# A change to a kernel

A Trainium2 kernel in raw Bass. Each change is traced through the code before it is run; then its result is given, and at the end why.

## The inputs

From the reference program:

~~~python
D_MODEL = 2048
BATCH = 1
SEQ = 256
DEPTH = 1
DEC_BATCH = 8
DEC_SEQ = 8
PAST_LEN = 2048
PAGE_SIZE = 128
N_HEADS = 16
HEAD_DIM = 64
N_KV = 4
GROUP = N_HEADS // N_KV
CMP_LEN = 32
CMP_STRIDE = 16
SEL_BLOCK = 64
SEL_TOP = 16
WINDOW = 512
Q_CHUNK = 64
WIN_QBLK = 128
SSM_WIDTH = D_MODEL // 2
SSM_GROUP = 16
SSM_NGROUPS = SSM_WIDTH // SSM_GROUP
SSM_STATE = 64
D_FF = ((-(-8 * D_MODEL // 3)) + 255) // 256 * 256
Q_COLS = N_HEADS * HEAD_DIM
KV_COLS = N_KV * HEAD_DIM
IN_COLS = Q_COLS + 6 * KV_COLS + 3 * N_HEADS + SSM_WIDTH + 2 * D_MODEL
EPS = 1e-6
NEG = -1e30
FORCE_SCORE = 1e4
kernel_name = 'nsa_s5_gated_hybrid_step'
~~~

The reference program's inputs, by name, type and shape:

~~~text
x_prompt: float32 [1, 256, 2048]
x_sample: float32 [8, 8, 2048]
cache_kv: float32 [1, 160, 128, 4, 4, 64]
state_win: float32 [1, 8, 512, 2, 4, 64]
state_ssm_re: float32 [1, 8, 64, 64]
state_ssm_im: float32 [1, 8, 64, 64]
page_table: int32 [8, 16]
g_mix: float32 [1, 2048]
w_in: float32 [1, 2048, 7728]
w_cmp_pe: float32 [1, 2, 32, 64]
w_cmp_pool: float32 [1, 2, 32]
w_cmp_phi: float32 [1, 2, 64, 64]
w_attn_out: float32 [1, 1024, 2048]
ssm_lam_re: float32 [1, 64, 64]
ssm_lam_im: float32 [1, 64, 64]
ssm_log_dt: float32 [1, 64]
ssm_b_re: float32 [1, 64, 64, 16]
ssm_b_im: float32 [1, 64, 64, 16]
ssm_c_re: float32 [1, 64, 16, 64]
ssm_c_im: float32 [1, 64, 16, 64]
ssm_d: float32 [1, 1024]
w_glu: float32 [1, 1024, 4096]
w_out: float32 [1, 2048, 2048]
g_ffn: float32 [1, 2048]
w_gate: float32 [1, 2048, 5632]
w_up: float32 [1, 2048, 5632]
w_down: float32 [1, 5632, 2048]
g_final: float32 [2048]
~~~

## The kernel

This version passes the check below. Parts that the changes do not touch are left out, as marked.

~~~python
from contextlib import ExitStack, contextmanager
import numpy as np
import concourse.bass as bass
from concourse import mybir
F32 = mybir.dt.float32
F32R = mybir.dt.float32r
I32 = mybir.dt.int32
ALU = mybir.AluOpType
ACT = mybir.ActivationFunctionType
AX_X = mybir.AxisListType.X
P = 128
DM = 2048
SEQ = 256
NB, NQ = 8, 8
NT = SEQ + NB * NQ
KT = DM // P
NH, HD, NKV, GRP = 16, 64, 4, 4
PAST, PAGE = 2048, 128
NPG = PAST // PAGE
WIN = 512
NG, NS, CH = 64, 64, 16
# ... lines 22 to 24 left out
L = 8
NCH = NT // L
NPC = SEQ // L
GH = NG // 2
EPS = 1e-6
BIG = 1e30
FORCED = 1e4
NC_P = 15
# ... lines 33 to 39 left out
def slope(h):
    return float(2.0 ** (-8.0 * (h + 1) / NH))
# ... lines 42 to 51 left out
    bias, valid = [], []
    for qt in range(2):
# ... lines 54 to 65 left out
    for br in range(3):
# ... lines 67 to 75 left out
    at, cols = {}, 0
    for name, a in parts.items():
        at[name] = (cols, cols + a.shape[1])
# ... lines 79 to 90 left out
_, CAT = small_constants()
CW = max(b for _, b in CAT.values())
def build(nc, ins, outs):
# ... lines 94 to 98 left out
    with ExitStack() as ctx:
        def sb(name, shape, dt=F32):
            return ctx.enter_context(nc.sbuf_tensor(name, shape, dt))
        sems, blocks, used = {}, [0], []
        lasting = ("raw_landed", "hi_ready", "split_ready", "tile_full", "bank_free", "stored", "y_stored", "x_spilled", "half_early", "sg_out", "early_")
        def S(name):
            if name not in sems:
                sems[name] = nc.alloc_semaphore(name if name.startswith(lasting) else f"{name}_{blocks[0]}")
            return sems[name]
# ... lines 108 to 114 left out
        PS = [ctx.enter_context(nc.psum_tensor(f"bank{i}", [P, 512], F32)) for i in range(8)]
        ctx.enter_context(nc.allow_non_contiguous_dma(reason="small parameter tables"))
        cst = sb("cst", [P, CW])
        ones = sb("ones", [P, P])
        xT = sb("xT", [P, KT, NT])
        oT = sb("oT", [P, 8, NT])
        ysT = sb("ysT", [P, 8, NT])
        gcol = sb("gcol", [P, 48])
        gN = sb("gN", [P, 2, 48])
# ... lines 124 to 129 left out
        rstd = sb("rstd", [P, NT])
# ... lines 131 to 136 left out
        place = {}
# ... lines 138 to 145 left out
            place["arena"] = stack.enter_context(nc.sbuf_tensor(name, [P, size], F32))
        def C(name, rows=P):
            a, b = CAT[name]
            return cst[0:rows, a:b]
        def scratch(region=None, size=None):
            if region is None:
                region, size = place["arena"][:, :], place["size"]
            at = [0]
            def take(width):
                a = at[0]
                at[0] += width
                assert at[0] <= size, at[0]
                return region[:, a:a + width]
            return take
        ident = C("ident")
# ... lines 161 to 172 left out
        def load_tile(eng, job, i, s, slot_queue=None):
# ... lines 174 to 220 left out
        def follow(eng, jobs, split, reads, ahead=False):
# ... lines 222 to 238 left out
        def follow_flat(eng, jobs, split, reads, begun=0):
# ... lines 240 to 266 left out
        with ExitStack() as alias:
            early = alias.enter_context(nc.sbuf_tensor("early", [P, 2 * KT * NT], F32))
        actr = kept.enter_context(nc.sbuf_tensor("actr", [P, 2, KT, NT], F32R))
        kvT = kept.enter_context(nc.sbuf_tensor("kvT", [P, 12, NT], F32))
        qT = kept.enter_context(nc.sbuf_tensor("qT", [P, 8, NT], F32))
        uT = oT
        UTa_flat = ysT[:, :, :].rearrange("p k n -> p (k n)")
        with ExitStack() as alias:
# ... lines 275 to 280 stand in the diff
        take = scratch()
# ... lines 282 to 290 left out
        TOK = [P, P, NT - 2 * P]
# ... lines 292 to 315 left out
        gates = Gates(0, MG_S5, early="_s")
# ... lines 317 to 557 left out
        halves_w.enter_context(nc.sbuf_tensor("half_raw_place", [P, 3 * 8 * P], F32))
# ... lines 559 to 627 left out
        inner.enter_context(nc.sbuf_tensor("state_par_place", [P, 2560], F32))
# ... lines 629 to 632 left out
        take = scratch()
# ... lines 634 to 646 left out
        PK = take(2 * 9 * GH).rearrange("p (r k g) -> p r k g", r=2, k=9)
        NPI = take(9 * GH).rearrange("p (k g) -> p k g", k=9)
        NPR = take(9 * GH).rearrange("p (k g) -> p k g", k=9)
        RK = take(2 * GH * L).rearrange("p (r g s) -> p r g s", r=2, g=GH)
# ... lines 651 to 658 left out
        EB = [take_ys(256).rearrange("p (r s c) -> p r s c", r=2, s=L) for _ in range(4)]
# ... lines 660 to 890 left out
                def link(ins):
                    order[0] += 1
                    ins.then_inc(S("s5_order"), 1)
                    dve.wait_ge(S("s5_order"), order[0])
# ... lines 895 to 1044 left out
        inner = phase.enter_context(ExitStack())
        open_arena(inner, "arena2b")
        take = scratch(mid[:, :], 8192)
        kvp = take(3 * 1536).rearrange("p (t n) -> p t n", t=3)
        Sb = [take(4 * SEQ).rearrange("p (h k) -> p h k", h=4) for _ in range(2)]
        Pc = take(512).rearrange("p (h c) -> p h c", h=NH)
# ... lines 1051 to 1057 stand in the diff
        Gp = take(4 * 32).rearrange("p (a c) -> p a c", a=4)
        Gr = take(2 * P).rearrange("p (g n c) -> p g n c", g=2, n=4)
        kcT = take(32).rearrange("p (g c) -> p g c", g=2)
# ... lines 1061 to 1067 stand in the diff
        EARLY_AT = 4
        QP, RQ = 4, 4
        NQUAD = NPG // QP
        EARLY = 2 * QP
        x_flat, ys_flat = (buf[:, :, :].rearrange("p k n -> p (k n)") for buf in (xT, ysT))
# ... lines 1073 to 1078 stand in the diff
            b, q, j = n // NPG, n // QP % NQUAD, n % QP
            n = b * NPG + j * NQUAD + q
            at = sp.value_load(ptab[0:1, n:n + 1], min_val=0, max_val=n_pool - 1)
            sp.dma_start(dst, page_rows[bass.ds(at, 1), :, :].rearrange("o t n -> (o t) n")).then_inc(S(landed), 16)
# ... lines 1083 to 1087 left out
        with program() as block:
            @block.sync
            def _(sp):
# ... lines 1091 to 1093 left out
                for t in range(2):
                    sp.dma_start(kvr_prompt[0, 0, t * P:(t + 1) * P].rearrange("t a g d -> t (a g d)"),
                                 kvp[:, t, 0:1024]).then_inc(S("kv_stored"), 16)
                    sp.dma_start(win_prompt[0, 0, t * P:(t + 1) * P].rearrange("t a g d -> t (a g d)"),
                                 kvp[:, t, 1024:1536]).then_inc(S("kv_stored"), 16)
                sp.dma_start(kvr_sample[0].rearrange("b t a g d -> (b t) (a g d)"), kvp[0:64, 2, 0:1024]).then_inc(S("kv_stored"), 16)
                for b in range(NB):
# ... lines 1101 to 1107 stand in the diff
                        sp.wait_ge(S("ptab_landed"), 16)
                        sp.wait_ge(S("w_used"), gates.n)
                        for n in range(EARLY):
                            q, j = n // QP, n % QP
                            load_page(sp, early[:, ((1 - q) * QP + j) * 1024:((1 - q) * QP + j + 1) * 1024], n, f"early_quad{q}")
                        sp.dma_start(early[:, 8192:10240], kbias[:, 0:PAST]).then_inc(S("early_bias"), 16)
                        sp.wait_ge(S("kv_stored"), 13 * 16)
# ... lines 1115 to 1119 left out
            def _(pool):
# ... lines 1121 to 1123 left out
                nc.gpsimd.tensor_copy(ks[:, 0:2, :], kvT[:, 4:6, SEQ:NT]).then_inc(S("qs_ready"), 1)
                nc.gpsimd.tensor_copy(ks[:, 2:4, :], kvT[:, 8:10, SEQ:NT]).then_inc(S("qs_ready"), 1)
# ... lines 1126 to 1129 left out
                nc.gpsimd.tensor_tensor(pw[:, :, 32:39], poolw[:, :, 0, 0:7], poolw[:, :, 1, 1:8], ALU.add)
                for b in range(NB):
                    for g in range(2):
                        nc.gpsimd.tensor_tensor(qst[b][:, g, :].rearrange("p (h n q) -> p h n q", h=2, n=4),
# ... lines 1134 to 1139 stand in the diff
                act.dma_start(sg_dram[:, MG_S5 - 1, :], sgb[1]).then_inc(S("sg_out1"), 16)
                for b in range(2):
                    act.wait_ge(S(f"y_stored{b}"), 32 * (NPART // 2))
                for n, (t, c) in enumerate(kv_turns):
                    if n % 2:
                        act.wait_ge(S("turn_full"), n + 1)
                        nc.scalar.copy(kvp[0:TOK[t], t, c * 512:(c + 1) * 512], PS[4 + n % 4][0:TOK[t], :]).then_inc(S("turned_act"), 1)
# ... lines 1147 to 1163 left out
                for n in range(NW + 1):
                    if n < NW:
                        KE = P * (work[n][0] + 1)
                        for h in range(4):
                            if h % 2 == 0:
                                act.wait_ge(S("pmax_ready"), 2 * n + h // 2 + 1)
                            ins = nc.scalar.activation(Sb[n % 2][:, h, 0:KE], Sb[n % 2][:, h, 0:KE], ACT.Exp,
                                                       bias=nmx[:, n, h:h + 1], accum_out=rs[:, n, h:h + 1])
# ... lines 1172 to 1185 left out
            def _(pe):
# ... lines 1187 to 1234 left out
                for n in range(NW + 2):
                    if n < NW:
                        qt, br, g = work[n]
                        KE = P * (qt + 1)
# ... lines 1239 to 1248 left out
                    if 1 <= n <= NW:
                        m = n - 1
                        qt = work[m][0]
# ... lines 1252 to 1254 left out
                        for kb in range(qt + 1):
                            for h in range(4):
                                tr = nc.tensor.transpose(PS[4 + kb][:, h * P:(h + 1) * P], Sb[m % 2][:, h, kb * P:(kb + 1) * P], ident)
                        tr.then_inc(S("pt_full"), 1)
                    if n >= 2:
                        m = n - 2
                        qt, br, g = work[m]
                        pe.wait_ge(S("pt_copied"), m + 1)
                        if m >= 2:
                            pe.wait_ge(S("o_done"), m - 1)
                        for h in range(4):
                            for kb in range(qt + 1):
                                mm = pe.matmul(PS[6 + m % 2][:, h * 64:(h + 1) * 64], PTs[m % 2][:, kb, h, :],
                                               kvp[:, kb, (768 if br == 0 else 1280) + g * 64:(768 if br == 0 else 1280) + (g + 1) * 64],
# ... lines 1269 to 1279 stand in the diff
                V = nc.vector
                dve.wait_ge(S("sg_out1"), 16 * ((MG_S5 - 1) // 2))
                V.tensor_tensor(sgb[1], PS[1][:, 0:NT], rstd[:, :], ALU.mult).then_inc(S("last_gate_read"), 1)
                order = [0]
                def link(ins):
                    order[0] += 1
                    ins.then_inc(S("p_order"), 1)
                    dve.wait_ge(S("p_order"), order[0])
# ... lines 1288 to 1307 left out
                for n in range(4):
                    ins = V.tensor_copy(Vbd[n * 32:(n + 1) * 32, :, n, :], PS[7][n * 32:(n + 1) * 32, 64:320].rearrange("p (g d) -> p g d", g=4))
                ins.then_inc(S("pcv_copied"), 1)
                D()
                for qt in range(2):
                    dve.wait_ge(S("pcs_full"), qt + 1)
                    bias = C("biascp")[:, qt * 240:(qt + 1) * 240].rearrange("p (h c) -> p h c", h=NH)
                    valid = C("validcp")[:, qt * NC_P:(qt + 1) * NC_P].unsqueeze(1).broadcast_to([P, NH, NC_P])
                    for par in range(2):
                        for g in (par, par + 2):
                            hs = slice(4 * g, 4 * g + 4)
                            ins = V.tensor_tensor(Sc[:, hs, :], PS[(6, 2)[par]][:, :].rearrange("p (h c) -> p h c", h=NH)[:, hs, 0:NC_P],
# ... lines 1320 to 1326 left out
                    dve.wait_ge(S("pc_exp"), qt + 1)
                    link(V.tensor_reduce(cs_, Sc, AX_X, ALU.add))
                    V.tensor_tensor(Pc[:, :, 0:NC_P], Sc, valid, ALU.mult).then_inc(S("pc_ready"), 1)
                    D()
                    link(V.reciprocal(cs_, cs_))
                    if qt:
                        dve.wait_ge(S("pco_done"), qt)
# ... lines 1334 to 1340 stand in the diff
                dve.wait_ge(S("pco_done"), 2)
                for n in range(NW + 2):
                    if n < NW:
                        qt, br, g = work[n]
                        KE = P * (qt + 1)
                        if n >= 2:
                            dve.wait_ge(S("pt_full"), n - 1)
                        for pair in range(2):
                            dve.wait_ge(S("s_full"), 2 * n + pair + 1)
                            for h in (2 * pair, 2 * pair + 1):
                                ins = V.scalar_tensor_tensor(out=Sb[n % 2][:, h, 0:KE], in0=C("distp")[:, SEQ - KE:SEQ], scalar=-slope(4 * g + h),
# ... lines 1352 to 1357 left out
                    if n >= 2:
                        m = n - 2
                        qt, br, g = work[m]
                        dve.wait_ge(S("o_full"), m + 1)
                        dve.wait_ge(S("p_ready"), m + 1)
                        link(V.reciprocal(rs[:, m, :], rs[:, m, :]))
# ... lines 1364 to 1376 stand in the diff
                used.clear()
        phase.close()
        kept.close()
        last = phase.enter_context(ExitStack())
        open_arena(last, "arena3")
# ... lines 1382 to 1388 stand in the diff
            quad[q] = take(QP * 1024).rearrange("p (j n) -> p j n", j=QP)
# ... lines 1390 to 1394 left out
        pageA = [quad[n // QP][:, n % QP, :] for n in range(RP)]
# ... lines 1396 to 1400 left out
        PT2 = [take(512) for _ in range(2)]
        Ss = [take(PAST + NQ) for _ in range(2)] + [Ss2]
        Sws = [take(WIN + NQ) for _ in range(2)]
# ... lines 1404 to 1411 left out
        plS = take_ys(4 * P).rearrange("p (a c) -> p a c", a=4)
# ... lines 1413 to 1421 stand in the diff
        actr = phase.enter_context(nc.sbuf_tensor("act2", [P, 2, KT, NT], F32R))
        open_weights(phase, "w2")
        with ExitStack() as alias:
            hF = alias.enter_context(nc.sbuf_tensor("hxF", [P, 2 * KT * NT], F32))
        hx = phase.enter_context(nc.sbuf_tensor("hx", [P, 2, KT, NT], F32R))
        open_arena(phase, "arena4")
        take = scratch()
# ... lines 1429 to 1431 left out
        take_c = scratch(cst[:, spare[0]:spare[1]], spare[1] - spare[0])
# ... lines 1433 to 1447 left out
        LAST = FC - 1
# ... lines 1449 to 1470 stand in the diff
            @block.sync
            def _(sp):
                def load_quad(b, q):
                    at = b * NQUAD + q
                    if at >= RQ:
                        sp.wait_ge(S("pool_full"), at - RQ + 1)
# ... lines 1477 to 1483 stand in the diff
                def load_window_keys(m):
                    sp.wait_ge(S("turned"), TURN["window", m - 2, 1] + 1)
# ... lines 1486 to 1567 left out
            def _(pe):
                def turn_bank(*key):
                    n = TURN[key]
                    if n >= 2:
                        pe.wait_ge(S("turn_copied"), n - 1)
                    return PS[6 + n % 2]
                def score_bank(*key):
                    n = SCORE[key]
                    if n >= 2:
                        pe.wait_ge(S("score_read"), n - 1)
                    return PS[2 + n % 2]
                def turn_and_pool(b, q):
                    for pair in range(2):
                        bank = turn_bank("keys", b, 2 * q + pair)
                        for j in range(2):
                            n = (b * NQUAD + q) * QP + 2 * pair + j
                            page_wait(pe, n)
                            for g in range(2):
                                tr = nc.tensor.transpose(bank[:, (2 * j + g) * P:(2 * j + g + 1) * P],
# ... lines 1587 to 1601 left out
                def turn_pooled(b):
                    bank = turn_bank("pooled", b, 0)
                    pe.wait_ge(S("pooled_kept"), b + 1)
# ... lines 1605 to 1610 stand in the diff
                    for g in range(2):
                        mm = pe.matmul(bank[g * 64:(g + 1) * 64, :], qst[b][:, g, :], KTc[q % 2][:, g, :], start=True, stop=True)
                    mm.then_inc(S("score_full"), 1)
                def turn_p(k, n):
                    bank = turn_bank("p", k, n)
                    pe.wait_ge(S("p_ready"), 2 * k + (1 if n < 4 else 2))
                    if n < 5:
                        for j in range(4):
                            src = Ss[k % 3][:, (4 * n + j) * P:(4 * n + j + 1) * P] if n < 4 else Sws[k % 2][:, j * P:(j + 1) * P]
                            tr = nc.tensor.transpose(bank[:, j * P:(j + 1) * P], src, ident)
                    else:
                        nc.tensor.transpose(bank[0:NQ, 0:P], Ss[k % 3][:, PAST:PAST + NQ], ident)
                        tr = nc.tensor.transpose(bank[0:NQ, P:2 * P], Sws[k % 2][:, WIN:WIN + NQ], ident)
                    tr.then_inc(S("turned"), 1)
                def times_v(m, k):
                    pe.wait_ge(S("turn_copied"), TURN["p", m, k] + 1)
                    if k == 4 and m >= 2:
                        pe.wait_ge(S(f"wv_landed{m % 2}"), 48 * (m // 2))
                    if k == 0:
# ... lines 1630 to 1635 stand in the diff
                            for g in range(NKV):
                                r = slice(32 * g, 32 * (g + 1))
                                if k < 5:
                                    w = PT2[k % 2][:, j * P + 32 * g:j * P + 32 * (g + 1)]
# ... lines 1640 to 1699 left out
                def turn_y(n):
# ... lines 1701 to 1703 left out
                    bank = turn_bank("y", 0, n)
                    for j in range(4):
                        tr = nc.tensor.transpose(bank[:, j * P:j * P + TOK[t]], yn[0:TOK[t], t, (4 * c + j) * P:(4 * c + j + 1) * P],
                                                 ident[0:TOK[t], 0:TOK[t]])
                    tr.then_inc(S("turned"), 1)
# ... lines 1709 to 1723 stand in the diff
                        times_v(k, 0)
                    if m is not None:
                        turn_recent(m)
                    scores(f, 1)
                    if m is not None:
                        turn_pc(m)
                    if k is not None:
                        turn_p(k, 2)
# ... lines 1732 to 1738 stand in the diff
                        turn_p(k, 3)
                        times_v(k, 2)
                    if with_y:
# ... lines 1742 to 1745 left out
                    if m is not None:
                        group_sum(m)
                    if k is not None:
                        turn_p(k, 4)
# ... lines 1750 to 1763 stand in the diff
                        times_v(k, 5)
# ... lines 1765 to 1833 left out
                def turn_rows(n):
# ... lines 1835 to 1837 left out
                    for t in range(3):
                        for j in range(4):
                            tr = nc.tensor.transpose(PS[4 + t][0:TOK[t], j * P:(j + 1) * P], xr[:, 4 * n + j, t * P:t * P + TOK[t]], ident)
# ... lines 1841 to 1851 left out
            def _(act):
                def turned(*key):
                    n = TURN[key]
                    act.wait_ge(S("turned"), n + 1)
                    return PS[6 + n % 2]
                def copy_keys(b, q):
                    for u in range(2):
                        bank = turned("keys", b, 2 * q + u)
                        if u == 0 and b * NQUAD + q >= 2:
                            act.wait_ge(S("score_full"), SCORE["keys", b - (q < 2), (q - 2) % NQUAD] + 1)
                        nc.scalar.copy(KTc[q % 2][:, :, u * 256:(u + 1) * 256].rearrange("p g (t k) -> p t g k", t=2),
                                       bank[:, :].rearrange("p (t g k) -> p t g k", t=2, g=2)).then_inc(S("turn_copied"), 1)
                def copy_p(k, n):
# ... lines 1865 to 1875 stand in the diff
                        act.wait_ge(S("cv_full"), m)
                    for v in range(2):
                        ins = nc.scalar.activation(plS[:, 2 * v:2 * v + 2, :], bank[:, 256 * v:256 * (v + 1)].rearrange("p (a c) -> p a c", a=2),
                                                   ACT.Gelu_apprx_tanh, bias=pec[:, v:v + 1])
                    ins.then_inc(S("turn_copied"), 1)
                def copy_od(k):
                    act.wait_ge(S("odT_full"), k + 1)
                    for h in range(2):
                        ins = nc.scalar.copy(oT[h * 64:(h + 1) * 64, :, k * NQ + SEQ:k * NQ + SEQ + NQ],
# ... lines 1885 to 1908 left out
                def gelu_y(n):
                    c, t = n // 3, n % 3
                    bank = turned("y", 0, n)
                    if n == 0:
                        act.wait_ge(S("v_kept"), NQUAD * (NB - 1) + 2)
                    part = (slice(None), slice(4 * c, 4 * c + 4), slice(t * P, t * P + TOK[t]))
                    A.activation(y_raw[part], bank[:, :].rearrange("p (j n) -> p j n", j=4)[:, :, 0:TOK[t]],
                                 ACT.Gelu_apprx_tanh).then_inc(S("turn_copied"), 1)
                    act.wait_ge(S("turn_copied"), TURN["y", 0, n] + 1)
                    A.copy(y_hi[part], y_raw[part]).then_inc(S("y_rounded"), 1)
# ... lines 1919 to 1932 stand in the diff
                    if m is not None:
                        compressed_exp(m)
                    if k is not None:
                        exp_recent(k)
                    if m is not None:
                        copy_recent(m)
# ... lines 1939 to 1945 stand in the diff
                        gelu_y(0)
                        gelu_y(1)
                    if k is not None:
# ... lines 1949 to 1960 stand in the diff
                        gelu_y(5)
                def glu_round(n):
                    round_tile(act, job_glu, n // 2, n % 2)
                def gate_sigmoid(c):
                    act.wait_ge(S(f"sgb_back{c}"), 16)
                    A.activation(gb[c % 3], gb[c % 3], ACT.Sigmoid).then_inc(S("sgb_ready"), 1)
                def during_glu(i, s):
# ... lines 1968 to 1972 left out
                        act.wait_ge(S("m_ready"), t - 1)
# ... lines 1974 to 1979 stand in the diff
                        branch_sigmoid(t - 13)
                def round_m(t):
                    act.wait_ge(S("m_ready"), KT + t + 1)
                    A.copy(actr[:, 0, t, :], xT[:, t, :]).then_inc(S("m_rounded"), 1)
                def branch_sigmoid(c):
                    act.wait_ge(S(f"sga_back{c}"), 16)
                    A.activation(ga[:, 4 * c:4 * c + 4, :], ga[:, 4 * c:4 * c + 4, :], ACT.Sigmoid).then_inc(S("sga_ready"), 1)
# ... lines 1987 to 2081 left out
            def _(dve):
                V = nc.vector
                order = [0]
                def link(ins):
                    order[0] += 1
                    ins.then_inc(S("s_order"), 1)
                    dve.wait_ge(S("s_order"), order[0])
                def scored(*key):
                    n = SCORE[key]
                    dve.wait_ge(S("score_full"), n + 1)
                    return PS[2 + n % 2]
                def keep_pooled(b):
                    dve.wait_ge(S("pool_full"), NQUAD * (b + 1))
# ... lines 2095 to 2106 stand in the diff
                    link(V.tensor_tensor(Pcs, PS[4][:, 0:NC_S], C("biascs"), ALU.add))
                    V.tensor_reduce(mx3[:, 0:1], Pcs, AX_X, ALU.max, negate=True).then_inc(S("cmax_ready"), 1)
                def compressed_scale(m):
                    rs3 = rs3s[m % 2]
                    dve.wait_ge(S("cexp_ready"), m + 1)
                    link(V.reciprocal(rs3[:, 0:1], rs3[:, 0:1]))
# ... lines 2113 to 2119 left out
                    V.tensor_tensor(Sws[m % 2][:, 0:WIN], bank[:, :], kbw[:, NQ:NQ + WIN], ALU.add).then_inc(S("score_read"), 1)
                    bank = scored("new", m, 0)
                    V.tensor_tensor(Ss[m % 3][:, PAST:PAST + NQ], bank[:, 0:NQ], kbw[:, 0:NQ], ALU.add)
                    V.tensor_tensor(Sws[m % 2][:, WIN:WIN + NQ], bank[:, NQ:2 * NQ], kbw[:, NQ + WIN:], ALU.add).then_inc(S("score_read"), 1)
# ... lines 2124 to 2168 left out
                    V.tensor_tensor(y_lo[part], y_raw[part], y_hi[part].bitcast(F32), ALU.subtract).then_inc(S("y_split"), 1)
# ... lines 2170 to 2186 stand in the diff
                    if with_y:
                        rest_y(0)
                        rest_y(1)
                    if m is not None and not with_y:
                        maxima(m)
                    keep_scores(f, 3)
                    if with_y:
                        rest_y(2)
                        rest_y(3)
                        dve.wait_ge(S("v_kept"), NQUAD * NB)
# ... lines 2197 to 2330 left out
def kernel(**inputs):
# ... lines 2332 to 2334 left out
    arrays, ins, outs = {}, [], []
# ... lines 2336 to 2341 left out
        ins.append(ap[0] if name in _MATRICES else ap)
    for i, shape in enumerate(_OUTS):
        outs.append(nc.dram_tensor(f"out_{i}_dram", shape, F32, kind="ExternalOutput").ap())
# ... lines 2345 to 2347 left out
~~~

## The check

Each version is built for the chip and then run in the instruction-level simulator with its race detector on. The run must end, and the outputs must be finite and agree with the reference within bounds. A version can fail by a data race, a semaphore race, a deadlock, NaN or inf, wrong values, a read of memory that it has not written, or a refusal by the build. The simulator fills memory that was never written with NaN and refuses most reads of bytes that still belong to an earlier tile.

## Change 1, to the kernel above

~~~diff
--- before.py
+++ after.py
@@ -275,6 +275,9 @@
             alias.enter_context(nc.sbuf_tensor("w1_place", [P, 6 * KT * P], F32))
             raw3 = [alias.enter_context(nc.sbuf_tensor(f"half_raw{r}", [P, 8 * P], F32)) for r in range(3)]
             state_par = alias.enter_context(nc.sbuf_tensor("state_par", [P, 2560], F32))
+        with ExitStack() as alias:
+            alias.enter_context(nc.sbuf_tensor("unit_place", [P, 3840], F32))
+            unit_in = alias.enter_context(nc.sbuf_tensor("unit_in", [P, 2056], F32))
         phase = ExitStack()
         open_weights(phase, "w1")
         open_arena(phase, "arena1")
@@ -1051,7 +1054,8 @@
         PcT = take(512)
         take = scratch()
         PTs = [take(4 * SEQ).rearrange("p (b h q) -> p b h q", b=2, h=4) for _ in range(2)]
-        oacc = take(2 * 1024).rearrange("p (t h d) -> p t h d", t=2, h=NH)
+        top2b = place["size"]
+        oacc = [place["arena"][:, top2b - 1024 * (t + 1):top2b - 1024 * t].rearrange("p (h d) -> p h d", h=NH) for t in range(2)]
         ot = [take(256).rearrange("p (h d) -> p h d", h=4) for _ in range(2)]
         nmx, rs, wgt = (take(64).rearrange("p (n h) -> p n h", h=4) for _ in range(3))
         pl = take(2 * 2 * 16).rearrange("p (a c) -> p a c", a=4)
@@ -1061,7 +1065,8 @@
         Vbd = take(4 * 256).rearrange("p (g n d) -> p g n d", g=4, n=4)
         cm, cs_, cw = (take(NH) for _ in range(3))
         Sc = take(NH * NC_P).rearrange("p (h c) -> p h c", h=NH)
-        work = [(qt, br, g) for qt in range(2) for br in range(2) for g in range(NKV)]
+        take(2048)
+        work = [(1, br, g) for br in range(2) for g in range(NKV)]
         NW = len(work)
         kv_turns = [(t, c) for t in range(3) for c in (0, 1, 2)]
         gates = gates_p
@@ -1073,6 +1078,11 @@
         qst = [ys_flat[:, b * 128:(b + 1) * 128].rearrange("p (g r) -> p g r", g=2) for b in range(NB)]
         wns = [x_flat[:, v * 2048:(v + 1) * 2048].rearrange("p (t n) -> p t n", t=4) for v in range(2)]
         vnews = [x_flat[:, 4096 + v * 512:4096 + (v + 1) * 512].rearrange("p (a n) -> p a n", a=2) for v in range(2)]
+        units = [(br, g) for br in range(2) for g in range(NKV)]
+        NU = len(units)
+        u_q = unit_in[:, 0:1024].rearrange("p (h q) -> p h q", h=8)
+        u_k = [unit_in[:, 1280 + 512 * br:1536 + 512 * br].rearrange("p (c k) -> p c k", c=2) for br in range(2)]
+        u_v = [kvp[:, 0, 768 + 512 * br:1024 + 512 * br] for br in range(2)]
         n_pool = cache_kv.shape[1]
         page_rows = cache_kv[0].rearrange("n t a g d -> n t (a g d)")
         def load_page(sp, dst, n, landed):
@@ -1101,7 +1111,7 @@
                     sp.dma_start(win_sample[0, b, WIN - NQ:WIN].rearrange("t a g d -> t (a g d)"),
                                  kvp[b * NQ:(b + 1) * NQ, 2, 1024:1536]).then_inc(S("kv_stored"), 16)
                 for b in range(NB):
-                    sp.wait_ge(S("o_full"), 2 * b + 1)
+                    sp.wait_ge(S("o_full"), b + 1)
                     sp.dma_start(win_sample[0, b, 0:WIN - NQ].rearrange("t a g d -> t (a g d)"),
                                  state_win[0, b, NQ:WIN].rearrange("t a g d -> t (a g d)")).then_inc(S("stored"), 16)
                     if b == EARLY_AT:
@@ -1134,6 +1144,12 @@
                                                 qT[:, 4 * g:4 * g + 4, SEQ + b * NQ:SEQ + (b + 1) * NQ].unsqueeze(1).broadcast_to([P, 2, 4, NQ]),
                                                 C("half").unsqueeze(2).unsqueeze(3).broadcast_to([P, 2, 4, NQ]), ALU.mult).then_inc(S("queries_staged"), 1)
                 pool.wait_ge(S("queries_staged"), 2 * NB)
+                pool.wait_ge(S("kv_stored"), 13 * 16)
+                pool.wait_ge(S("w_used"), gates.n)
+                nc.gpsimd.tensor_copy(u_q, qT[:, :, 0:P]).then_inc(S("unit_staged"), 1)
+                for br in range(2):
+                    nc.gpsimd.tensor_copy(u_k[br], kvT[:, 4 + 4 * br:6 + 4 * br, 0:P]).then_inc(S("unit_staged"), 1)
+                pool.wait_ge(S("unit_staged"), 3)
             @block.scalar
             def _(act):
                 act.wait_ge(S("last_gate_read"), 1)
@@ -1269,11 +1285,10 @@
                                                start=kb == 0, stop=kb == qt)
                         mm.then_inc(S("o_full"), 1)
                 pe.wait_ge(S("o_done"), NW)
-                for n in range(4):
-                    t, c = n // 2, n % 2
+                for c in range(2):
                     for j in range(4):
-                        tr = nc.tensor.transpose(PS[2 + n][:, j * P:(j + 1) * P],
-                                                 oacc[:, t, 2 * (4 * c + j):2 * (4 * c + j) + 2, :].rearrange("p h d -> p (h d)"), ident)
+                        tr = nc.tensor.transpose(PS[2 + c][:, j * P:(j + 1) * P],
+                                                 oacc[1][:, 2 * (4 * c + j):2 * (4 * c + j) + 2, :].rearrange("p h d -> p (h d)"), ident)
                     tr.then_inc(S("ot_full"), 1)
             @block.vector
             def _(dve):
@@ -1334,7 +1349,7 @@
                     link(V.tensor_tensor(cw, cs_, gN[:, qt, 0:NH], ALU.mult))
                     dve.wait_ge(S("pco_full"), qt + 1)
                     for b in range(2):
-                        ins = V.tensor_tensor(oacc[:, qt, 8 * b:8 * b + 8, :], PS[4 + b][:, :].rearrange("p (h d) -> p h d", h=8),
+                        ins = V.tensor_tensor(oacc[qt][:, 8 * b:8 * b + 8, :], PS[4 + b][:, :].rearrange("p (h d) -> p h d", h=8),
                                               cw[:, 8 * b:8 * b + 8].unsqueeze(2).broadcast_to([P, 8, 64]), ALU.mult)
                     ins.then_inc(S("pco_done"), 1)
                 D()
@@ -1364,13 +1379,12 @@
                         link(V.tensor_tensor(wgt[:, m, :], rs[:, m, :], gN[:, qt, (br + 1) * NH + 4 * g:(br + 1) * NH + 4 * g + 4], ALU.mult))
                         link(V.tensor_tensor(ot[m % 2], PS[6 + m % 2][:, 0:256].rearrange("p (h d) -> p h d", h=4),
                                              wgt[:, m, :].unsqueeze(2).broadcast_to([P, 4, 64]), ALU.mult))
-                        V.tensor_tensor(oacc[:, qt, 4 * g:4 * g + 4, :], oacc[:, qt, 4 * g:4 * g + 4, :], ot[m % 2], ALU.add).then_inc(S("o_done"), 1)
+                        V.tensor_tensor(oacc[qt][:, 4 * g:4 * g + 4, :], oacc[qt][:, 4 * g:4 * g + 4, :], ot[m % 2], ALU.add).then_inc(S("o_done"), 1)
                 gate_out(dve, gates, gates.n // 2 - 1)
-                for n in range(4):
-                    t, c = n // 2, n % 2
-                    dve.wait_ge(S("ot_full"), n + 1)
-                    V.tensor_copy(oT[:, 4 * c:4 * c + 4, t * P:(t + 1) * P], PS[2 + n][:, :].rearrange("p (j q) -> p j q", j=4)).then_inc(S("ot_ready"), 1)
-                dve.wait_ge(S("ot_ready"), 4)
+                for c in range(2):
+                    dve.wait_ge(S("ot_full"), c + 1)
+                    V.tensor_copy(oT[:, 4 * c:4 * c + 4, P:2 * P], PS[2 + c][:, :].rearrange("p (j q) -> p j q", j=4)).then_inc(S("ot_ready"), 1)
+                dve.wait_ge(S("ot_ready"), 2)
             @block.gpsimd
             def _(pool):
                 nc.clear_and_free_semaphores(used)
@@ -1382,7 +1396,10 @@
         take = scratch()
         take_ys = scratch(ys_flat, 8 * NT)
         spare = (CAT["distp"][0], CAT["validcp"][1])
-        take_c = scratch(cst[:, spare[0]:spare[1]], spare[1] - spare[0])
+        take_c = scratch(cst[:, CAT["biascp"][0]:spare[1]], spare[1] - CAT["biascp"][0])
+        take_g = scratch(cst[:, CAT["gatesel"][0]:CAT["gatesel"][1]], CAT["gatesel"][1] - CAT["gatesel"][0])
+        dist0 = C("distp")[:, P:2 * P]
+        oacc0 = oacc[0]
         RP = RQ * QP
         quad = [None] * RQ
         for q in (1, 0):
@@ -1413,9 +1430,14 @@
         vcs = take(256)
         kcs = take_c(2 * P).rearrange("p (g c) -> p g c", g=2)
         Pcs = take_c(NC_S)
-        pcT = take_c(P)
-        ods = [take_from(P).rearrange("p (u d) -> p u d", u=2) for take_from in (take, take_c)]
+        pcT = C("distp")[:, 0:P]
+        ods = [take_g(P).rearrange("p (u d) -> p u d", u=2) for _ in range(2)]
         imp0, imp1, msk = (take_c(NBLK) for _ in range(3))
+        take(1024)
+        u_s = [PT2[v].rearrange("p (h k) -> p h k", h=4) for v in range(2)]
+        u_t = Sws[1][:, 0:512]
+        u_o = rstd[:, 0:256].rearrange("p (h d) -> p h d", h=4)
+        u_max, u_sum, u_wgt = (take_g(4 * NU).rearrange("p (n h) -> p n h", h=4) for _ in range(3))
         last.close()
         with ExitStack() as alias:
             aF = alias.enter_context(nc.sbuf_tensor("actF", [P, 2 * KT * NT], F32))
@@ -1449,22 +1471,31 @@
         def page_wait(eng, n):
             loads = n // RP + (n % RP >= EARLY)
             if loads:
-                eng.wait_ge(S(f"page_landed{n % RP}"), 16 * loads)
+                eng.wait_ge(S(f"page_landed{n % RP // 2}"), 32 * loads)
             else:
                 eng.wait_ge(S(f"early_quad{n // QP}"), 16 * QP)
         TURN, SCORE = {}, {}
-        turns_of = {"keys": 2, "window": 2, "p": 1, "y": 1, "pooled": 1}
+        turns_of = {"keys": 2, "window": 2, "p": 1, "y": 1, "pooled": 1, "u": 1, "o": 1}
+        def turned_before(t, q):
+            return NQUAD * t + q - 1 if t < 2 and (t or q) else None
+        def scored_before(t, q):
+            n = NQUAD * t + q
+            return ((0, 1) if n == 0 else (n + 1,)) if t < 2 and n + 1 < NU else ()
         for t in range(NB + 2):
             f, m, k = (b if 0 <= b < NB else None for b in (t, t - 1, t - 2))
             y = 0 if t == NB - 1 else None
-            order = (("keys", f, 0), ("keys", f, 1), ("p", k, 0), ("p", k, 1), ("window", m, 0), ("p", k, 2), ("keys", f, 2),
-                     ("p", k, 3), ("y", y, 0), ("y", y, 1), ("p", k, 4), ("y", y, 2), ("keys", f, 3), ("y", y, 3), ("p", k, 5),
-                     ("pooled", f, 0), ("y", y, 4), ("y", y, 5))
+            o = 0 if t == 2 else None
+            order = (("u", turned_before(t, 0), 0), ("keys", f, 0), ("u", turned_before(t, 1), 0), ("keys", f, 1), ("o", o, 0), ("o", o, 1),
+                     ("p", k, 0), ("p", k, 1), ("window", m, 0), ("p", k, 2), ("u", turned_before(t, 2), 0), ("keys", f, 2),
+                     ("p", k, 3), ("y", y, 0), ("y", y, 1), ("p", k, 4), ("y", y, 2), ("u", turned_before(t, 3), 0), ("keys", f, 3),
+                     ("y", y, 3), ("p", k, 5), ("u", NU - 1 if t == 1 else None, 0), ("pooled", f, 0), ("y", y, 4), ("y", y, 5))
             for key in order if t < NB else (("window", m, 0), *(("p", k, n) for n in range(6))):
                 if key[1] is not None:
                     for u in range(turns_of[key[0]]):
                         TURN[key[0], key[1], turns_of[key[0]] * key[2] + u] = len(TURN)
-            for key in (("keys", f, 0), ("keys", f, 1), ("window", m, 0), ("new", m, 0), ("keys", f, 2), ("keys", f, 3)):
+            u = [tuple(("u", n, 0) for n in scored_before(t, q)) for q in range(NQUAD)]
+            for key in (*u[0], ("keys", f, 0), *u[1], ("keys", f, 1), ("window", m, 0), ("new", m, 0), *u[2], ("keys", f, 2),
+                        *u[3], ("keys", f, 3)):
                 if key[1] is not None:
                     SCORE[key] = len(SCORE)
         with program() as block:
@@ -1477,7 +1508,7 @@
                         sp.wait_ge(S("v_kept"), at - RQ + 1)
                     for j in range(QP):
                         n = at * QP + j
-                        load_page(sp, pageA[n % RP], n, f"page_landed{n % RP}")
+                        load_page(sp, pageA[n % RP], n, f"page_landed{n % RP // 2}")
                 def load_window(m, half, landed):
                     sp.dma_start(wns[m % 2][:, :, 256 * half:256 * (half + 1)],
                                  state_win[0, m, :, half].rearrange("(t p) g d -> p t (g d)", p=P)).then_inc(S(landed), 16)
@@ -1605,6 +1636,45 @@
                     for a in range(4):
                         tr = nc.tensor.transpose(bank[:, a * P:(a + 1) * P], pq[:, a * P:(a + 1) * P], ident)
                     tr.then_inc(S("turned"), 1)
+                def unit_scores(n):
+                    br, g = units[n]
+                    a = (g % 2) * 64
+                    bank = score_bank("u", n, 0)
+                    for h in range(4):
+                        mm = pe.matmul(bank[:, h * P:(h + 1) * P], u_q[a:a + 64, (g // 2) * 4 + h, :], u_k[br][a:a + 64, g // 2, :],
+                                       start=True, stop=True)
+                    mm.then_inc(S("score_full"), 1)
+                def turn_unit(n):
+                    bank = turn_bank("u", n, 0)
+                    pe.wait_ge(S("u_exp"), n + 1)
+                    for h in range(4):
+                        tr = nc.tensor.transpose(bank[:, h * P:(h + 1) * P], u_s[n % 2][:, h, :], ident)
+                    tr.then_inc(S("turned"), 1)
+                def unit_out(n):
+                    br, g = units[n]
+                    pe.wait_ge(S("turn_copied"), TURN["u", n, 0] + 1)
+                    if n >= 2:
+                        pe.wait_ge(S("u_done"), n - 1)
+                    at = 256 * (n % 2)
+                    for h in range(4):
+                        mm = pe.matmul(PS[5][:, at + h * 64:at + (h + 1) * 64], u_t[:, h * P:(h + 1) * P], u_v[br][:, g * 64:(g + 1) * 64],
+                                       start=True, stop=True)
+                    mm.then_inc(S("u_full"), 1)
+                def turn_prompt(c):
+                    bank = turn_bank("o", 0, c)
+                    pe.wait_ge(S("u_done"), NU)
+                    for j in range(4):
+                        tr = nc.tensor.transpose(bank[:, j * P:(j + 1) * P],
+                                                 oacc0[:, 2 * (4 * c + j):2 * (4 * c + j) + 2, :].rearrange("p h d -> p (h d)"), ident)
+                    tr.then_inc(S("turned"), 1)
+                def ahead_of(t, q):
+                    if turned_before(t, q) is not None:
+                        turn_unit(turned_before(t, q))
+                    for n in scored_before(t, q):
+                        unit_scores(n)
+                def behind(t, q):
+                    if turned_before(t, q) is not None:
+                        unit_out(turned_before(t, q))
                 def scores(b, q):
                     bank = score_bank("keys", b, q)
                     pe.wait_ge(S("turn_copied"), TURN["keys", b, 2 * q + 1] + 1)
@@ -1630,6 +1700,8 @@
                         pe.wait_ge(S("v_kept"), NQUAD * (m + 1))
                         if m:
                             pe.wait_ge(S("so_done"), m)
+                        else:
+                            pe.wait_ge(S("u_done"), NU)
                     for br in ((0,) if k < 4 else (1,) if k == 4 else (0, 1)):
                         out = PS[5][:, br * 64:(br + 1) * 64]
                         for j in range(4 if k < 5 else 1):
@@ -1709,15 +1781,22 @@
                 for t in range(NB):
                     f, m, k, last_k = (b if 0 <= b < NB else None for b in (t, t - 1, t - 2, t - 3))
                     with_y = t == NB - 1
+                    ahead_of(t, 0)
                     turn_and_pool(f, 0)
+                    behind(t, 0)
                     if m is not None:
                         compress(m)
                     scores(f, 0)
                     if last_k is not None:
                         turn_od(last_k)
+                    ahead_of(t, 1)
                     turn_and_pool(f, 1)
+                    behind(t, 1)
                     if m is not None:
                         compressed_scores(m)
+                    if t == 2:
+                        for c in range(2):
+                            turn_prompt(c)
                     if k is not None:
                         turn_p(k, 0)
                         turn_p(k, 1)
@@ -1732,7 +1811,9 @@
                         times_v(k, 1)
                     if m is not None:
                         recent_scores(m)
+                    ahead_of(t, 2)
                     turn_and_pool(f, 2)
+                    behind(t, 2)
                     if m is not None:
                         compressed_values(m)
                     if k is not None:
@@ -1750,14 +1831,20 @@
                         times_v(k, 3)
                     if with_y:
                         turn_y(2)
+                    ahead_of(t, 3)
                     turn_and_pool(f, 3)
+                    behind(t, 3)
                     if with_y:
                         turn_y(3)
                     if k is not None:
                         turn_p(k, 5)
                         times_v(k, 4)
                     scores(f, 3)
+                    if t == 1:
+                        turn_unit(NU - 1)
                     turn_pooled(f)
+                    if t == 1:
+                        unit_out(NU - 1)
                     if with_y:
                         turn_y(4)
                     if k is not None:
@@ -1865,11 +1952,32 @@
                     bank = turned("p", k, n)
                     if 6 * k + n >= 2:
                         act.wait_ge(S("pv_used"), 6 * k + n - 1)
+                    else:
+                        act.wait_ge(S("u_full"), NU)
                     if n < 5:
                         nc.scalar.copy(PT2[n % 2], bank[:, :]).then_inc(S("turn_copied"), 1)
                     else:
                         nc.scalar.copy(PT2[n % 2][0:NQ, 0:256], bank[0:NQ, 0:256]).then_inc(S("turn_copied"), 1)
                 A = nc.scalar
+                def unit_exp(n):
+                    act.wait_ge(S("u_max"), n + 1)
+                    for h in range(4):
+                        ins = A.activation(u_s[n % 2][:, h, :], u_s[n % 2][:, h, :], ACT.Exp, bias=u_max[:, n, h:h + 1], accum_out=u_sum[:, n, h:h + 1])
+                    ins.then_inc(S("u_exp"), 1)
+                def copy_unit(n):
+                    bank = turned("u", n, 0)
+                    if n:
+                        act.wait_ge(S("u_full"), n)
+                    A.copy(u_t, bank[:, :]).then_inc(S("turn_copied"), 1)
+                def copy_prompt(c):
+                    bank = turned("o", 0, c)
+                    A.copy(oT[:, 4 * c:4 * c + 4, 0:P], bank[:, :].rearrange("p (j q) -> p j q", j=4)).then_inc(S("turn_copied"), 1)
+                def copy_ahead(t, q):
+                    if turned_before(t, q) is not None:
+                        copy_unit(turned_before(t, q))
+                def exp_behind(t, q):
+                    for n in scored_before(t, q):
+                        unit_exp(n)
                 def gelu(m):
                     bank = turned("pooled", m, 0)
                     if m:
@@ -1919,14 +2027,21 @@
                 for t in range(NB):
                     f, m, k, last_k = (b if 0 <= b < NB else None for b in (t, t - 1, t - 2, t - 3))
                     with_y = t == NB - 1
+                    copy_ahead(t, 0)
                     copy_keys(f, 0)
+                    exp_behind(t, 0)
                     if k is not None:
                         exp_cache(k)
                     if m is not None:
                         copy_compressed(m)
+                    copy_ahead(t, 1)
                     copy_keys(f, 1)
+                    exp_behind(t, 1)
                     if last_k is not None:
                         copy_od(last_k)
+                    if t == 2:
+                        for c in range(2):
+                            copy_prompt(c)
                     if k is not None:
                         copy_p(k, 0)
                         copy_p(k, 1)
@@ -1939,7 +2054,9 @@
                         copy_pc(m)
                     if k is not None:
                         copy_p(k, 2)
+                    copy_ahead(t, 2)
                     copy_keys(f, 2)
+                    exp_behind(t, 2)
                     if k is not None:
                         copy_p(k, 3)
                     if with_y:
@@ -1949,12 +2066,16 @@
                         copy_p(k, 4)
                     if with_y:
                         gelu_y(2)
+                    copy_ahead(t, 3)
                     copy_keys(f, 3)
+                    exp_behind(t, 3)
                     if with_y:
                         gelu_y(3)
                         round_tile(act, job_glu, 0, 0)
                     if k is not None:
                         copy_p(k, 5)
+                    if t == 1:
+                        copy_unit(NU - 1)
                     gelu(f)
                     if with_y:
                         gelu_y(4)
@@ -1974,6 +2095,7 @@
                     A.activation(sG[s], PS[2 * s + 1][:, 0:NT], ACT.Sigmoid).then_inc(S("sigmoid_ready"), 1)
                     if t == 9:
                         act.wait_ge(S("so_done"), NB)
+                        act.wait_ge(S("turn_copied"), TURN["o", 0, 1] + 1)
                         for n in range(2):
                             A.copy(o_hi[:, 4 * n:4 * n + 4, :], oT[:, 4 * n:4 * n + 4, :]).then_inc(S("o_rounded"), 1)
                     if t >= 13:
@@ -2095,12 +2217,42 @@
                     if b:
                         dve.wait_ge(S("turned"), TURN["pooled", b - 1, 0] + 1)
                     V.tensor_copy(pq, PS[b % 2][:, :]).then_inc(S("pooled_kept"), 1)
+                def unit_bias(n):
+                    br, g = units[n]
+                    bank = scored("u", n, 0)
+                    s = u_s[n % 2]
+                    if n >= 2:
+                        dve.wait_ge(S("turned"), TURN["u", n - 2, 0] + 1)
+                    for h in range(4):
+                        ins = V.scalar_tensor_tensor(out=s[:, h, :], in0=dist0, scalar=-slope(4 * g + h), in1=bank[:, h * P:(h + 1) * P],
+                                                     op0=ALU.mult, op1=ALU.add)
+                    ins.then_inc(S("score_read"), 1)
+                    dve.wait_ge(S("score_read"), SCORE["u", n, 0] + 1)
+                    V.tensor_reduce(u_max[:, n, :], s, AX_X, ALU.max, negate=True).then_inc(S("u_max"), 1)
+                def unit_add(n):
+                    br, g = units[n]
+                    dve.wait_ge(S("u_exp"), n + 1)
+                    link(V.reciprocal(u_sum[:, n, :], u_sum[:, n, :]))
+                    link(V.tensor_tensor(u_wgt[:, n, :], u_sum[:, n, :], gN[:, 0, (br + 1) * NH + 4 * g:(br + 1) * NH + 4 * g + 4], ALU.mult))
+                    dve.wait_ge(S("u_full"), n + 1)
+                    link(V.tensor_tensor(u_o, PS[5][:, 256 * (n % 2):256 * (n % 2 + 1)].rearrange("p (h d) -> p h d", h=4),
+                                         u_wgt[:, n, :].unsqueeze(2).broadcast_to([P, 4, 64]), ALU.mult))
+                    V.tensor_tensor(oacc0[:, 4 * g:4 * g + 4, :], oacc0[:, 4 * g:4 * g + 4, :], u_o, ALU.add).then_inc(S("u_done"), 1)
+                    dve.wait_ge(S("u_done"), n + 1)
+                def bias_ahead(t, q):
+                    n = NQUAD * t + q - 2
+                    if t < 2 and n >= 0:
+                        unit_add(n)
+                    for n in scored_before(t, q):
+                        unit_bias(n)
                 def keep_scores(b, q):
                     bank = scored("keys", b, q)
                     if q == 0 and b == 0:
                         dve.wait_ge(S("early_bias"), 16)
                     if q == 0 and b >= 3:
                         dve.wait_ge(S("turned"), TURN["p", b - 3, 5] + 1)
+                    if q == 0 and b == 2:
+                        dve.wait_ge(S("u_full"), NU)
                     V.tensor_tensor(Ss[b % 3][:, q * 512:(q + 1) * 512], bank[:, :], kbs[:, q * 512:(q + 1) * 512], ALU.add).then_inc(S("score_read"), 1)
                 def compressed_max(m):
                     dve.wait_ge(S("cs_full"), m + 1)
@@ -2170,17 +2322,24 @@
                 for t in range(NB):
                     f, m, k = (b if 0 <= b < NB else None for b in (t, t - 1, t - 2))
                     with_y = t == NB - 1
+                    if t == 2:
+                        for n in (NU - 2, NU - 1):
+                            unit_add(n)
+                    bias_ahead(t, 0)
                     keep_scores(f, 0)
                     if m is not None:
                         compressed_max(m)
                     if m is not None:
                         compressed_scale(m)
+                    bias_ahead(t, 1)
                     keep_scores(f, 1)
                     if m is not None:
                         keep_recent(m)
                     if m is not None:
                         keep_compressed(m)
+                    bias_ahead(t, 2)
                     keep_scores(f, 2)
+                    bias_ahead(t, 3)
                     if m is not None:
                         choose(m)
                     keep_pooled(f)
~~~

### Trace

1. The diff, hunk by hunk.
 - `unit_in` [P, 2056] is placed behind a 3840-float filler, aliasing the `w1` region.
 - `oacc` becomes two 1024-float tiles at the top of arena2b, with `take(2048)` as guard. `work` keeps only qt = 1, so NW goes from 16 to 8.
 - `units` are 8 pairs (br, g); `u_q`, `u_k` lie in `unit_in` and `u_v` in `kvp`. The SP wait on `o_full` becomes `b + 1`.
 - GpSimd stages q and k under `unit_staged`. The final turns handle only tile 1 (PS[2], PS[3]), and `ot_ready` ends at 2.
 - In the decode phase `take_c` starts at `biascp`, `take_g` uses `gatesel`, `pcT` lies in `distp`, and `ods` moves. `u_s` = PT2, `u_t` = Sws[1], `u_o` = rstd.
 - `page_landed` is shared by two pages with waits of 32.
 - TURN gains "u" and "o", SCORE gains "u". PE, ScalarE and VectorE gain the unit pipeline: PS[2]/PS[3] scores, PS[6]/PS[7] turns, PS[5] output halves.

2. Prompt loop. NW = 8, so the last SP wait, b = 7, needs `o_full` 8, which PE reaches. The PTs, Sb and PS[6 + m % 2] indices use n or m and stay consistent. `o_done` ends at 8. At qt = 1 the K range is 256 and still reads V of both token tiles. The gate insertions in this loop are left out; whether they depend on NW is not printed.

3. Staging. Does GpSimd overwrite live weights? It waits `w_used` at `gates.n` and `kv_stored` at 13*16 before `tensor_copy(u_q, ...)`. The weight reads are therefore over. The copies read qT and kvT in SBUF, legal for GpSimd, and `pool.wait_ge(S("unit_staged"), 3)` covers all three increments. `early` covers 10240 floats, the size of `actr`; `unit_in` lies behind actr, kvT, qT and the filler, so those DMAs do not reach it. Operand partitions for `unit_scores` are a = 0 or 64 on both q and k, so they match.

4. Shared page semaphore. RP = 16. For pages 8 and 9 the first load gives loads = 1, wait 32: both DMAs complete. For page 16, in slot 0, loads = 1 and the name is `page_landed0`; pages 16 and 17 supply 32. Page 32 waits 64. Can generation two fill in for generation one? `load_quad` waits `pool_full` and `v_kept` for quad at - 4, and those follow waits on both pages of each pair. The Trainium skill (DMA: Bandwidth & Descriptors) warns of two DMAs on one semaphore when a partial count is accepted; here only the full sum of everything issued is accepted. Closed.

5. TURN order. t = 0: keys0 (banks 6, 7), u0, keys1, u1, keys2, u2, keys3, pooled. PE calls `ahead_of` before each `turn_and_pool` and turns unit 4t + q - 1. ScalarE calls `copy_ahead` before `copy_keys`. At t = 1, q = 0 both take u3; at q = 3 both take u6; then u7 follows keys3 and precedes pooled on both. At t = 2, "o" 0 and 1 follow keys1 and precede p0 on both. The tables agree.

6. SCORE order. Slot 0: u0, u1, keys0; slot 1: u2, keys1; slot 3: u4, keys3; slot 6: u7, keys; slot 7 has none. At t = 1, `recent_scores` precedes `ahead_of(t, 2)`, matching window, new, u7, keys2. VectorE runs keep_recent before `bias_ahead(t, 2)`. `score_read` increments once per table entry, so waiting SCORE + 1 after `unit_bias` is exact.

7. Is there a cycle? Slot N: PE turns unit N-1 after `u_exp` N; ScalarE did that exp in slot N-2 (slot 0 for units 0 and 1); VectorE supplied `u_max` there. `unit_out(n)` runs in slot n+1 and needs `u_done` n-1, which is unit n-2, added in VectorE slot n after `u_full` n-1 from PE slot n-1. `copy_unit(n)` needs `u_full` n, from PE slot n. For n = 7, `unit_out` needs `u_done` 6, unit 5, added in VectorE slot 7. Units 6 and 7 are added at the head of t = 2, before `keep_scores(2, 0)`; `turn_prompt` waits for 8. No cycle.

8. Reuse of `u_s`. `unit_bias(2)` overwrites PT2[0] after `turned` covers u0. The final PT2 reads by transposes end before `u_full` 8, for which `copy_p(0, 0)` and `copy_p(0, 1)` wait. `u_t` in Sws[1] is rewritten only after `act.wait_ge(S("u_full"), n)`; keep_recent(1) at t = 2 follows `unit_add(7)`, which waited `u_full` 8. Ss[2] first gets scores at b = 2 under the new `u_full` NU wait. Closed.

9. Masks and constants. For qt = 0 the old slice was `distp[:, SEQ - KE:SEQ]` with KE = 128, so 128:256; `dist0` is exactly that. `pcT` uses 0:128 only. `take_c` now begins behind distp, and its `assert at[0] <= size` guards growth. `take_g` takes 2*128 + 3*32 = 352 floats; the width of `gatesel` and any late read of it are left out.

10. Accumulation. `oacc0` receives the compressed part in the prompt phase, under `pco_done`. `unit_add` multiplies by gN columns (br + 1) * NH + 4g, the index used before, with tile 0. Each add is followed by a wait on `u_done`, and every intermediate goes through `link`. The eight units cover br 0, 1 and g 0..3 once. V is kvp tile 0, columns 768 and 1280, as in the old matmul. `take(1024)` in arena3 keeps other takes off its tail if both arenas end at one address; that function is left out.

11. PS[5]. PE writes half n % 2 for unit n while VectorE may still read the other half for unit n-1. Is that ordered? `unit_out(n)` waits only `u_done` n-1, i.e. units through n-2. The score wait for unit n+2 reaches back only into VectorE slot n, ahead of `unit_add(n-1)` in slot n+1. So nothing printed orders them. The bytes are disjoint: 0:256 against 256:512. The Trainium skill (PSUM) states that a TensorE write and a VectorE read in one bank and quadrant at once collide, disjoint columns included. On bytes there is no overlap. In time, for units 0 to 6, PE must turn unit n, do eight key transposes and their pooling, and wait for a ScalarE copy before `unit_out(n)`, whereas `unit_add(n-1)` is four short operations after an already reached `u_full`. A meeting is possible, not certain.

12. start=True in one half clears the written bits of the whole bank, but each 64-column group is a single matmul, so no partial sum is lost and the data of the other half stays. `times_v(0, 0)` waits `u_done` 8 before reusing the bank.

13. oT. `copy_prompt` writes columns 0:128 for all eight k; the prompt block writes 128:256; copy_od writes 256 onward. `o_hi` at t = 9 waits `so_done` and `turn_copied` past TURN["o", 0, 1]. All columns have a writer before the read.

14. Weighing. Counts, tables and reuse of slots agree. The riskiest access is `unit_out` into PS[5] beside the VectorE read; its bytes are kept apart by `at = 256 * (n % 2)` and reuse of a half by `pe.wait_ge(S("u_done"), n - 1)`. The residual danger is a collision judged by bank; after it come the left-out gate insertions and space in the carved regions. The forecast is a pass, with a bank conflict as the main alternative.

Verdict before the run: it passes the check (chance of passing: 64 in 100).

### Result

The version failed with a data race.

~~~text
PsumBankConflict: PSUM bank conflict (core 0): PE WRITE(bank5) and the earlier DVE READ(bank5) both use PSUM bank 5, partitions 0-31, and nothing orders them: the earlier instruction is DVE instruction #754 and engine PE is only synchronized with DVE instructions through #750.
Prior Instruction I-15405 : DVE TensorTensor wait:S[u_full_3]>=1 out=[dt.float32@rstd_set:[[320, 128], [1, 256]]] in=[dt.float32@bank5_set:[[512, 128], [1, 256]], dt.float32@cst_set+1377:[[1600, 128], [1, 4], [0, 64]]] op=AluOpType.mult  update:S[s_order_3]++1
Current Instruction I-8878 :  PE Matmult wait:S[turn_copied_3]>=6 out=[dt.float32@bank5_set+256:[[512, 128], [1, 64]]] in=[dt.float32@mid_set+832:[[8192, 128], [1, 64]], dt.float32@arena3_set+36384:[[39272, 128], [1, 128]]] start_tensor_calc=True stop_tensor_calc=True tile_size=(128, 128) tile_position=(0, 0) 
~~~

## Trying a fix

Step 11 found this fault: DVE #754 is the `u_o` multiply of `unit_add(0)`, and the PE Matmult at bank5+256 is `unit_out(1)`. `unit_out(n)` has to wait for `u_done` n, and `unit_add` has to move forward so that this wait closes no cycle.

~~~diff
--- before.py
+++ after.py
@@ -1654,6 +1654,6 @@
                     br, g = units[n]
                     pe.wait_ge(S("turn_copied"), TURN["u", n, 0] + 1)
-                    if n >= 2:
-                        pe.wait_ge(S("u_done"), n - 1)
+                    if n:
+                        pe.wait_ge(S("u_done"), n)
                     at = 256 * (n % 2)
                     for h in range(4):
@@ -2241,7 +2241,4 @@
                     dve.wait_ge(S("u_done"), n + 1)
                 def bias_ahead(t, q):
-                    n = NQUAD * t + q - 2
-                    if t < 2 and n >= 0:
-                        unit_add(n)
                     for n in scored_before(t, q):
                         unit_bias(n)
@@ -2255,4 +2252,6 @@
                         dve.wait_ge(S("u_full"), NU)
                     V.tensor_tensor(Ss[b % 3][:, q * 512:(q + 1) * 512], bank[:, :], kbs[:, q * 512:(q + 1) * 512], ALU.add).then_inc(S("score_read"), 1)
+                    if b < 2 and b + q:
+                        unit_add(NQUAD * b + q - 1)
                 def compressed_max(m):
                     dve.wait_ge(S("cs_full"), m + 1)
@@ -2324,6 +2323,5 @@
                     with_y = t == NB - 1
                     if t == 2:
-                        for n in (NU - 2, NU - 1):
-                            unit_add(n)
+                        unit_add(NU - 1)
                     bias_ahead(t, 0)
                     keep_scores(f, 0)
~~~

Each write of bank 5 now follows the previous unit's read. The wait alone would deadlock: `unit_add(3)` stood behind `compressed_max(0)`, whose `cs_full` likely comes from `compressed_scores(0)`, after `unit_out(4)`. After `keep_scores` of slot n, `unit_add(n - 1)` finds `u_full` n already set before those scores. Unit 7 stays at the head of t = 2. Remaining risks are left-out waits in `keep_compressed` or `maxima`, and a later fault that the first one hid. Chance of passing: 77 in 100.

The patched version deadlocked.

~~~text
DeadlockException: Deadlock detected!
simulate(): machine quiescent with 21 timeline(s) still parked — deadlock:
  core 0 I-13820: parked on DeviceAcquire { device: Engine { engine: Activation, component: WAIT_STAGE }, role: OTHER, parts: DeviceParts { mask: 65535, mode: 0 } }
  core 0 I-13820: parked on SemWait { wait: SyncWait { sync_type: semaphore, id: 179, ant_name: Some("u_max_3"), wait_mode: sem_ge_imm, wait_value: Some(7), wait_reg: None }, receive_overhead_ns: 8 }
  core 0 I-13821: parked on DeviceAcquire { device: Engine { engine: Activation, component: WAIT_STAGE }, role: OTHER, parts: DeviceParts { mask: 65535, mode: 0 } }
  core 0 I-13822: parked on DeviceAcquire { device: Engine { engine: Activation, component: WAIT_STAGE }, role: OTHER, parts: DeviceParts { mask: 65535, mode: 0 } }
[cut]
~~~

### A second try, on top of the first

The bank 5 conflict is gone; another fault of the change, which it hid, now shows. The message, cut after its first lines, parks ScalarE on `u_max_3` at 7: `unit_exp(6)`, from `exp_behind(1, 1)`. VectorE reaches `unit_bias(6)` in `bias_ahead(1, 1)`, behind `compressed_scale(0)`, which waits `cexp_ready` 1. That count likely comes from `compressed_exp(0)`, which ScalarE calls only after `unit_exp(6)`: a cycle, set off by placing `bias_ahead(t, 1)` after `compressed_scale(m)`. A repair has to give `u_max` 7 before that wait. Moving `bias_ahead(t, 1)` directly behind `keep_scores(f, 0)` keeps the SCORE order, u6 after keys (1, 0) and before keys (1, 1), and needs only PE's `ahead_of(1, 1)`. `unit_exp(7)` may stay: `compressed_exp(0)`, `copy_recent(0)` and `copy_pc(0)` precede it.

~~~diff
--- before.py
+++ after.py
@@ -2326,9 +2326,9 @@
                     bias_ahead(t, 0)
                     keep_scores(f, 0)
+                    bias_ahead(t, 1)
                     if m is not None:
                         compressed_max(m)
                     if m is not None:
                         compressed_scale(m)
-                    bias_ahead(t, 1)
                     keep_scores(f, 1)
                     if m is not None:
~~~

`unit_bias(6)` now needs only `score_full` of u6 and `turned` of u4, both from PE's `ahead_of(1, 1)`, before `compressed_scores(0)`. ScalarE then passes `unit_exp(6)` and reaches `compressed_exp(0)`, so `compressed_scale(0)` can proceed. The order of `score_read` is unchanged. Risks are a left-out wait in `keep_compressed` ahead of `unit_bias(7)`, and faults in later rounds or carved regions that no run has reached yet. Chance of passing: 76 in 100.

The patched version passed the check.

The run confirms both orderings together, though not on a chip; the first patch alone deadlocked, and the second was not run alone. The patch cures both faults: `unit_out` really waits for the previous read. It gives up the overlap of that write with the read, so the two halves no longer serve as a double buffer. Calling `exp_behind(t, 1)` after `compressed_exp(m)` would be another, untested place for the second repair, so a repair need not give `u_max` 7 before the `cexp_ready` wait, as the second try said. That `cexp_ready` comes from `compressed_exp`, and `cs_full` from `compressed_scores`, was inferred: those lines are left out, and the lines of the deadlock message shown do not include VectorE's wait.

## Why change 1 failed

The Trainium skill's PSUM page gives the deciding rule: a TensorE write and a VectorE read of one bank and quadrant collide even at disjoint columns. Before the change, the prompt outputs alternated between `PS[6]` and `PS[7]`, so `pe.wait_ge(S("o_done"), m - 1)` kept each write off the bank being read. The change took over that count for two halves of one bank, where it frees bytes only. A chip would be harmed whenever the two accesses overlap in time.

The second fault follows from program order. VectorE and ScalarE each run their queue in order, so a count must not be waited for ahead of an instruction that the producer of that count itself needs first. Before the change neither queue held unit work between the compressed maximum and its exponential.

The trace in hindsight. Step 11 went wrong in its last move only. It had the bank, both accesses, the missing edge and the skill's collision rule, and then weighed durations: "`unit_add(n-1)` is four short operations after an already reached `u_full`". That assumed VectorE reaches `unit_add` promptly, though its queue first holds `keep_scores` and, from t = 1, the compressed work, each with waits of its own. The race detector judges order by semaphores, so a likely gap in time closes nothing.

Step 14 rightly said that `pe.wait_ge(S("u_done"), n - 1)` guards the reuse of a half and that a collision judged by bank remains. Its error was to forecast a pass with that edge missing, and its list of dangers had no deadlock.

Step 7 concluded "No cycle" too early. Its slot numbers are sound, but it walked the unit work alone and left out the compressed work that shares the queues. Listing VectorE's and ScalarE's calls for t = 1 in full would have shown `compressed_scale(0)` ahead of `unit_bias(6)`, and `unit_exp(6)` ahead of `compressed_exp(0)`.

To carry over. When two different engines access one PSUM bank in the same 32-partition quadrant, require an order through semaphores between their accesses, even at disjoint columns. For column halves used as a double buffer, that means an edge from the previous half's read to the next half's write, starting at the first such pair; halves in different banks do not need it. A guess about timing does not replace that order. When new work is woven into in-order queues, check for cycles over the whole of each queue, not over the new work alone.
